# A change to a kernel

A Trainium2 kernel in Tile for eight cores. Each change is traced through the code before it is run; then its result is given, and at the end why.

## The inputs

From the reference program:

~~~python
D_MODEL = 2048
BATCH = 1
SEQ = 256
DEPTH = 2
CHUNK = 64
EPS = 1e-6
N_EVEN = (DEPTH + 1) // 2
N_ODD = DEPTH // 2
GMLP_BLOCK = 128
A_HEADS = 8
A_HEAD_DIM = D_MODEL // 2 // A_HEADS
D_A = A_HEADS * A_HEAD_DIM
POOL_WINDOWS = (2, 4, 8, 16)
B_GROUPS = len(POOL_WINDOWS)
B_GROUP_DIM = D_MODEL // 2 // B_GROUPS
D_B = B_GROUPS * B_GROUP_DIM
C_HEADS = 16
Q_LORA = 512
KV_LORA = 512
NOPE_DIM = 128
ROPE_DIM = 64
V_DIM = 128
ROPE_THETA = 10000.0
Q_BLOCK = 128
D_FF = -(-8 * D_MODEL // (3 * 256)) * 256
kernel_name = "hybrid_gmlp_pool_mla_stream_trunk"
_drawn_inputs = setup_float32
def setup_float32(seed: int = 0) -> dict:
    key = jax.random.key(0)
    ks = jax.random.split(key, 24)
    f32 = jnp.float32
    def w(k, shape, fan_in):
        return jax.random.normal(k, shape, f32) * (fan_in ** -0.5)
    def gain(k, shape):
        return 1.0 + 0.05 * jax.random.normal(k, shape, f32)
    return {
        'x': jax.random.normal(ks[0], (BATCH, SEQ, D_MODEL), f32),
        'g_mix': gain(ks[1], (DEPTH, D_MODEL)),
        'g_ffn': gain(ks[2], (DEPTH, D_MODEL)),
        'g_final': gain(ks[3], (D_MODEL,)),
        'w_in_ab': w(ks[4], (N_EVEN, D_MODEL, 2 * D_A + D_B), D_MODEL),
        'g_v': gain(ks[5], (N_EVEN, D_A)),
        'w_s': w(ks[6], (N_EVEN, A_HEADS, GMLP_BLOCK, GMLP_BLOCK), GMLP_BLOCK),
        'b_s': 1.0 + 0.1 * jax.random.normal(ks[7], (N_EVEN, A_HEADS, GMLP_BLOCK), f32),
        'w_pool': w(ks[8], (N_EVEN, B_GROUPS, B_GROUP_DIM, B_GROUP_DIM), B_GROUP_DIM),
        'pool_scale': 1.0 + 0.1 * jax.random.normal(ks[9], (N_EVEN, D_B), f32),
        'w_out_ab': w(ks[10], (N_EVEN, D_A + D_B, D_MODEL), D_A + D_B),
        'w_in_c': w(ks[11], (N_ODD, D_MODEL, Q_LORA + KV_LORA + ROPE_DIM), D_MODEL),
        'g_cq': gain(ks[12], (N_ODD, Q_LORA)),
        'g_ckv': gain(ks[13], (N_ODD, KV_LORA)),
        'w_uq': w(ks[14], (N_ODD, Q_LORA, C_HEADS * (NOPE_DIM + ROPE_DIM)), Q_LORA),
        'w_ukv': w(ks[15], (N_ODD, KV_LORA, C_HEADS * (NOPE_DIM + V_DIM)), KV_LORA),
        'w_out_c': w(ks[16], (N_ODD, C_HEADS * V_DIM, D_MODEL), C_HEADS * V_DIM),
        'w_gate': w(ks[17], (DEPTH, D_MODEL, D_FF), D_MODEL),
        'w_up': w(ks[18], (DEPTH, D_MODEL, D_FF), D_MODEL),
        'w_down': w(ks[19], (DEPTH, D_FF, D_MODEL), D_FF),
    }
def setup_float32(seed=0):
    import zlib
    import numpy as np
    out = dict(_drawn_inputs(seed))
    spreads = {}
    factors = {'g_v': 3.106, 'g_cq': 8.0, 'g_ckv': 6.845}
    for name, (base, spread) in spreads.items():
        noise = np.random.default_rng([zlib.crc32(name.encode()), seed]).standard_normal(out[name].shape)
        drawn = base * np.exp(spread * noise) if base else spread * noise
        out[name] = __import__('jax').numpy.asarray(drawn.astype(out[name].dtype))
    for name, factor in factors.items():
        out[name] = (out[name] * factor).astype(out[name].dtype)
    return out
def setup_inputs():
    return {k: jnp.asarray(v).astype(jnp.bfloat16) for k, v in setup_float32(0).items()}
~~~

## The kernel

This version passes the check below.

~~~python
import numpy as np
from contextlib import ExitStack
from concourse import mybir
import concourse.bass as bass
from concourse.libnrt import PhysicalAddress, get_dma_mask_from_physical, logical_to_physical_core_id
BF = mybir.dt.bfloat16
HF = mybir.dt.float16
F32 = mybir.dt.float32
ALU = mybir.AluOpType
ACTF = mybir.ActivationFunctionType
AX = mybir.AxisListType
BACKLOG = 2.6
NSEM = 37
A8 = ("core_a", "core_b", "hbm")
GROUPS = [list(range(8))]
EPS = 1e-6
WINDOWS = (2, 4, 8, 16)
def input_shard_spec():
    return {
        "g_ffn": (None, A8),
        "g_final": (A8,),
        "g_v": (None, A8),
        "w_s": (None, A8, None, None),
        "b_s": (None, A8, None),
        "w_pool": (None, ("core_a", "core_b"), None, "hbm"),
        "pool_scale": (None, A8),
        "w_out_ab": (None, None, A8),
        "w_uq": (None, None, A8),
        "w_ukv": (None, None, A8),
        "w_out_c": (None, None, A8),
        "w_gate": (None, None, A8),
        "w_up": (None, None, A8),
    }
def band_table():
    t = np.arange(256)
    out = np.zeros((4, 128, 384), np.float16)
    for g, win in enumerate(WINDOWS):
        b = np.zeros((256, 256), np.float32)
        for tt in t:
            cnt = min(tt + 1, win)
            b[max(0, tt - win + 1):tt + 1, tt] = 1.0 / cnt
            b[tt, tt] -= 1.0
        out[g, :, 0:256] = b[0:128, :]
        out[g, :, 256:384] = b[128:256, 128:256]
    return out
def rope_table():
    pos = np.arange(256, dtype=np.float32)
    inv = (10000.0 ** (-np.arange(0, 64, 2, dtype=np.float32) / 64)).astype(np.float32)
    ang = inv[:, None] * pos[None, :]
    c, s = np.cos(ang), np.sin(ang)
    cos = np.concatenate([c, c, c, c], 0)
    sin = np.concatenate([-s, s, -s, s], 0)
    key = np.stack([np.concatenate([c, c], 0).T.reshape(2, 128, 64), np.concatenate([-s, s], 0).T.reshape(2, 128, 64)], 2)
    key = key.transpose(1, 0, 2, 3).reshape(128, 256)
    return np.concatenate([cos, sin, key], 1).astype(np.float32)
def kernel(tc, ins, outs):
    nc = tc.nc
    out = outs[0]
    ET = mybir.EngineType
    es = ExitStack()
    with es:
        W = es.enter_context(tc.sbuf_pool(name="w", bufs=1))
        C = es.enter_context(tc.sbuf_pool(name="c", bufs=1))
        T = es.enter_context(tc.sbuf_pool(name="t", bufs=2))
        P = es.enter_context(tc.psum_pool(name="p", bufs=1))
        es.enter_context(tc.manual_schedule(engines={ET.PE, ET.SP, ET.Pool, ET.DVE, ET.Activation}))
        band_d = nc.inline_tensor(band_table().reshape(4 * 128, 384), name="bandtab")
        rope_d = nc.inline_tensor(rope_table(), name="ropetab")
        eye_d = nc.inline_tensor(np.eye(128, dtype=np.float32), name="eyetab")
        def gup(nm, dt=F32):
            return P.tile([128, 512 if dt == F32 else 1024], dt, name=nm, tag="gu", bufs=6)
        def sm(nm, dt=F32):
            return P.tile([128, 512 if dt == F32 else 1024], dt, name=nm, tag="sm", bufs=2)
        SYNC = mybir.DependencyInfo(mybir.DependencyClass.Sync, mybir.DependencyReason.DATA)
        queue = []
        def ld(o, i, cost, limit=BACKLOG, after=None):
            d = nc.sync.dma_start(out=o, in_=i)
            if after is not None:
                tc.add_manual_dep(d.ins, after.ins.name, SYNC)
            queue.append((d, cost))
            total = 0.0
            for prev, c in reversed(queue):
                total += c
                if total > limit:
                    if prev is not d:
                        tc.add_manual_dep(d.ins, prev.ins.name, SYNC)
                    break
            return d
        w8 = W.tile([128, 16, 256], BF, name="xinw", tag="w_oc")
        xtw = W.tile([128, 2, 16, 128], HF, name="xtw", tag="wd0")
        xt = [xtw[:, b] for b in range(2)]
        xin = w8[:].rearrange("p k n -> p (k n)").rearrange("p (b f) -> p b f", b=2)
        eye = C.tile([128, 128], F32, name="eye")
        eyeb = C.tile([128, 128], BF, name="eyeb")
        gm = C.tile([16, 128], BF, name="gm")
        gr = C.tile([16, 128], BF, name="gr")
        gf = C.tile([128, 32], F32, name="gf")
        nc.sync.dma_start(out=eye[:], in_=eye_d[:, :])
        nc.scalar.dma_start(out=gm[:], in_=ins["g_mix"][0].rearrange("(j p) -> j p", p=128))
        ld(xin[:, 0, :], ins["x"][0, 0:128, :], 1.45, 99)
        nc.scalar.dma_start(out=xin[:, 1, :], in_=ins["x"][0, 128:256, :])
        pid = nc.sync.partition_id()
        G_MIX1, G_FFN, G_V, G_POOL, G_C = 16, 18, 22, 23, 24
        s1 = W.tile([128, 24 * 512], BF, name="s1", tag="s1")
        w_in = s1[:, 0:8192].rearrange("p (k n) -> p k n", k=16)
        w_oab = s1[:, 8192:12288].rearrange("p (k n) -> p k n", k=16)
        winab = ins["w_in_ab"][0].rearrange("(k p) n -> p k n", p=128)
        for kk in range(0, 16, 8):
            ld(w_in[:, kk:kk + 8, 256:384], winab[:, kk:kk + 8, bass.ds(1024 + pid * 128, 128)], 1.46, 99)
        ws_in = C.tile([128, 128], BF, name="ws_in")
        band = C.tile([128, 384], HF, name="band")
        wp = C.tile([128, 2, 128], BF, name="wp")
        bsb = C.tile([128, 128], BF, name="bsb")
        xown = C.tile([128, 2, 256], BF, name="xown")
        small = [
            lambda: nc.sync.dma_start(out=ws_in[:], in_=ins["w_s"][0, 0]),
            lambda: nc.sync.dma_start(out=band[:], in_=band_d[bass.ds((pid // 2) * 128, 128), :]),
            lambda: nc.sync.dma_start(out=wp[:], in_=ins["w_pool"][0, 0].rearrange("(k p) n -> p k n", p=128)),
            lambda: nc.sync.dma_start(out=gr[0:2, :], in_=ins["g_mix"][1, bass.ds(pid * 256, 256)].rearrange("(j p) -> j p", p=128)),
        ]
        for kk in range(0, 16, 8):
            ld(w_in[:, kk:kk + 8, 0:256], winab[:, kk:kk + 8, bass.ds(2048 + (pid // 2) * 256, 256)], 1.57, 5.0)
            small[kk // 4]()
            small[kk // 4 + 1]()
        ld(w_in[:, 0:8, 384:512], winab[:, 0:8, bass.ds(pid * 128, 128)], 1.46, 5.0)
        nc.sync.dma_start(out=bsb[:], in_=ins["b_s"][0, 0:1, :].to_broadcast([128, 128]))
        ld(w_in[:, 8:16, 384:512], winab[:, 8:16, bass.ds(pid * 128, 128)], 1.46, 5.0)
        ld(xown[:], ins["x"][0, :, bass.ds(pid * 256, 256)].rearrange("(b p) f -> p b f", p=128), 0.3)
        oab4 = ins["w_out_ab"][0].rearrange("(k p) n -> p k n", p=128)
        for kk in (8, 12, 0, 4):
            ld(w_oab[:, kk:kk + 4, :], oab4[:, kk:kk + 4, :], 0.8, 5.0)
        def load_gu(layer, after=None):
            wg = W.tile([128, 16, 704], BF, name=f"wg{layer}", tag="wg")
            wu = W.tile([128, 16, 704], BF, name=f"wu{layer}", tag="wu")
            g4 = ins["w_gate"][layer].rearrange("(k p) n -> p k n", p=128)
            u4 = ins["w_up"][layer].rearrange("(k p) n -> p k n", p=128)
            for kt in range(16):
                limit = BACKLOG if kt > 6 else 2.2 if layer == 0 else 1.2
                ld(wg[:, kt, :], g4[:, kt, :], 0.55, limit, after=after if layer == 1 and kt == 5 else None)
                ld(wu[:, kt, :], u4[:, kt, :], 0.55, limit)
            return wg, wu
        def load_wd(layer, wd):
            src = ins["w_down"][layer].rearrange("(r f) n -> r f n", r=8)[:, :, bass.ds(pid * 256, 256)]
            for i in range(5):
                for h in range(2):
                    r = 2 * i + h
                    ld(wd[:, 4 + 8 * i + 4 * h:8 + 8 * i + 4 * h, :], src[4 * h:4 * h + 4, 128 * i:128 * i + 128, :].rearrange("r p n -> p r n"), 0.8)
                    if r < 8:
                        ld(wd[16 * r:16 * r + 16, 0:4, :], src[r, 640:704, :].rearrange("(p q) n -> p q n", q=4), 0.1)
        zero = C.tile([128, 256], BF, name="zero")
        nc.vector.memset(zero[:], 0.0)
        wcount = [0]
        def warm(n):
            wcount[0] += 1
            pw = sm(f"warm{wcount[0]}")
            for i in range(n):
                nc.tensor.matmul(pw[:, 0:256], zero[:, 0:128], zero[:], start=i == 0, stop=i == n - 1, skip_group_check=True)
        warm(16)
        nc.scalar.preload_act_table(ACTF.Gelu_apprx_tanh)
        nc.vector.tensor_copy(eyeb[:], eye[:])
        pgr = sm("pgr", BF)
        nc.tensor.transpose(pgr[:, 0:16], gm[:], eyeb[0:16, 0:16])
        nc.vector.tensor_copy(gf[:, 0:16], pgr[:, 0:16])
        stats = []
        for i in range(2):
            st = C.tile([128, 2, 128], F32, name=f"stat{i}")
            nc.gpsimd.memset(st[:], 0.0)
            if i == 0:
                nc.gpsimd.memset(st[32:33], 1.0)
            stats.append(st)
        qr = [C.tile([128, 256], HF, name=f"qr{h}") for h in range(2)]
        for h in range(2):
            nc.gpsimd.memset(qr[h][:], 0.0)
        xa = [C.tile([128, 16, 128], HF, name=f"xa{b}") for b in range(2)]
        xb = [C.tile([128, 16, 128], HF, name=f"xb{b}", tag=f"xb{b}") for b in range(2)]
        act = [[C.tile([128, 8, 2, 128], HF, name=f"act{b}{i}") for i in range(2)] for b in range(2)]
        act4 = C.tile([128, 8, 256], HF, name="act4")
        at = C.tile([128, 4, 256], HF, name="at_tail")
        a8 = act[0][0][:].rearrange("p r j t -> p r (j t)")
        y8 = act[0][1][:].rearrange("p r j t -> p r (j t)")
        ob8 = act[1]
        cbuf = [act4[:, :, b * 128:b * 128 + 128] for b in range(2)]
        vst = C.tile([128, 8, 2], F32, name="vst")
        fst = [C.tile([128, 8, 1], F32, name=f"fst{b}") for b in range(2)]
        BK = lambda b: slice(b * 128, b * 128 + 128)
        cur = {}
        def open_cc(n, shared):
            cm = tc.collective(replica_groups=GROUPS, shared_outs=shared, sems=n)
            cur["cm"] = cm
            cur["cc"] = cm.__enter__()
            cur["i"] = 0
        def close_cc():
            cur["cm"].__exit__(None, None, None)
        open_cc(NSEM, [t[:] for t in (*xa, *xb, at, *act[0], *act[1], act4, vst, *fst, stats[0], stats[1])])
        nc.gpsimd.dma_start(out=gr[2:6, :], in_=ins["g_ffn"][:, :].rearrange("l (j p) -> (l j) p", p=128))
        nc.gpsimd.dma_start(out=gr[6:7, :], in_=ins["g_v"][:, :])
        nc.gpsimd.dma_start(out=gr[7:8, :], in_=ins["pool_scale"][:, :])
        nc.gpsimd.dma_start(out=gr[8:12, :], in_=ins["g_cq"][0].rearrange("(k p) -> k p", p=128))
        nc.gpsimd.dma_start(out=gr[12:16, :], in_=ins["g_ckv"][0].rearrange("(k p) -> k p", p=128))
        epst = C.tile([128, 1], F32, name="epst")
        nc.gpsimd.memset(epst[:], EPS)
        onesf = C.tile([128, 128], F32, name="onesf")
        nc.gpsimd.memset(onesf[:], 1.0)
        onesb = C.tile([128, 128], BF, name="onesb")
        nc.gpsimd.memset(onesb[:], 1.0)
        onesD = C.tile([128, 1], F32, name="onesD")
        nc.gpsimd.memset(onesD[:], 1.0 / 2048)
        SM2 = 192.0
        ind = C.tile([128, 130], F32, name="ind")
        nc.gpsimd.memset(ind[:], 0.0)
        nc.gpsimd.memset(ind[0:16, 1:130], 1.0 / 512)
        nc.gpsimd.memset(ind[0:12, 1:130], 0.0)
        nc.gpsimd.memset(ind[0:12, 0:1], SM2 / 512)
        nc.gpsimd.memset(ind[0:8, 1:130], EPS / 2048)
        nc.gpsimd.memset(ind[0:8, 0:1], EPS * SM2 / 2048)
        nc.gpsimd.memset(ind[32:33, 1:130], EPS * EPS)
        nc.gpsimd.memset(ind[32:33, 0:1], EPS * EPS * SM2)
        ind8 = C.tile([128, 1], F32, name="ind8")
        nc.gpsimd.memset(ind8[:], 0.0)
        nc.gpsimd.memset(ind8[0:8, :], 1.0 / 2048)
        negt = C.tile([128, 64], BF, name="negt")
        nc.gpsimd.memset(negt[:], 0.0)
        nc.gpsimd.memset(negt[0:1, :], -1.0e30)
        indm = C.tile([128, 128], BF, name="indm")
        nc.gpsimd.memset(indm[:], 0.0)
        nc.gpsimd.memset(indm[0:1, 0:64], 1.0)
        def ag(dst, src, pat="R p f -> S p R f", **kw):
            cc = cur["cc"]
            s = cc.sems[cur["i"]]
            cur["i"] += 1
            n = cc.remote_dma_broadcast_einops(dst, src, remote_sem=s, repeat=pat, **kw)
            cc.wait_inc(s, n, acquire=[dst])
        STAT = "R p f -> S (R p) f"
        def mm(o, l, r, st, sp):
            nc.tensor.matmul(o, l, r, start=st, stop=sp, skip_group_check=True)
        newton = [0]
        def rsqrt_dve(o, ms, n, scale=1.0):
            newton[0] += 1
            xx = C.tile([128, n], F32, name=f"nwx{newton[0]}", tag=f"nwx{n}", bufs=2)
            ii = C.tile([128, n], mybir.dt.int32, name=f"nwi{newton[0]}", tag=f"nwi{n}", bufs=2)
            yy = C.tile([128, n], F32, name=f"nwy{newton[0]}", tag=f"nwy{n}", bufs=2)
            nc.vector.tensor_scalar(xx[:], ms, scale, EPS, ALU.mult, ALU.add)
            nc.vector.tensor_single_scalar(ii[:], xx[:].bitcast(mybir.dt.int32), 1, op=ALU.logical_shift_right)
            nc.vector.tensor_scalar(o.bitcast(mybir.dt.int32), ii[:], -1.0, float(0x5f1ffff9), ALU.mult, ALU.add)
            for c0, c1 in ((0.703952253, 0.703952253 * 2.38924456), (0.5, 1.5)):
                nc.vector.tensor_mul(yy[:], o, o)
                nc.vector.scalar_tensor_tensor(yy[:], yy[:], -c0, xx[:], ALU.mult, ALU.mult)
                nc.vector.scalar_tensor_tensor(o, yy[:], c1, o, ALU.add, ALU.mult)
        def rsqrt_ln(o, ms, bias=None):
            nc.scalar.activation(o, ms, ACTF.Ln, bias=epst[:, 0:1] if bias is None else bias)
            nc.scalar.activation(o, o, ACTF.Exp, scale=-0.5)
        def send_stat(sqs, stat, b, nm, row0=0):
            ps = sm("ss_" + nm)
            for j, s in enumerate(sqs):
                mm(ps[:, 0:128], onesb[:], s, j == 0, j == len(sqs) - 1)
            row = T.tile([1, 128], F32, name="row_" + nm, tag="row")
            nc.vector.tensor_copy(row[:], ps[0:1, 0:128])
            ag(stat[row0:row0 + 8, b, :], row[:], STAT)
        def diag_row(cols, nm):
            n = len(cols)
            pr = sm("row_" + nm)
            for b, col in enumerate(cols):
                dg = T.tile([128, 128], F32, name=f"dg_{nm}{b}", tag="dg", bufs=2)
                nc.vector.tensor_scalar_mul(dg[:], eye[:], col)
                mm(pr[:, BK(b)], onesf[:], dg[:], b == 0, b == n - 1)
            rs = C.tile([128, n * 128], F32, name="rsr_" + nm, tag=f"rsr{n}", bufs=4 // n)
            nc.scalar.copy(rs[:], pr[:, 0:n * 128])
            return rs
        def stat_col(stat, b, nm):
            ps = sm("col_" + nm)
            mm(ps[:, 0:1], stat[:, b, :], onesD[:], True, True)
            rc = C.tile([128, 1], F32, name="rc_" + nm)
            return ps, rc
        xss = C.tile([128, 2], F32, name="xss")
        sqx = W.tile([128, 2048], BF, name="sqx", tag="wmix")
        for b in range(2):
            if b == 0:
                nc.scalar.activation(sqx[:], xin[:, b, :], ACTF.Square, accum_out=xss[:, b:b + 1])
            for q in range(2):
                ptx = gup(f"ptx{b}{q}", BF)
                for k in range(8):
                    kt = 8 * q + k
                    nc.tensor.transpose(ptx[:, BK(k)], xin[:, b, kt * 128:kt * 128 + 128], eyeb[:])
                if b == 1 and q == 1:
                    for k in range(4, 8):
                        nc.scalar.activation(xt[b][:, 8 + k, :], ptx[:, BK(k)], ACTF.Copy, scale=gf[:, 8 + k:9 + k])
                for k in range(0, 4 if b == 1 and q == 1 else 8, 4):
                    kt = 8 * q + k
                    nc.vector.tensor_mul(xt[b][:, kt:kt + 4, :], ptx[:, k * 128:k * 128 + 512].rearrange("p (k t) -> p k t", k=4), gf[:, kt:kt + 4].unsqueeze(2).to_broadcast([128, 4, 128]))
        nc.scalar.activation(sqx[:], xin[:, 1, :], ACTF.Square, accum_out=xss[:, 1:2])
        rsc = C.tile([128, 2], F32, name="rsc")
        rsqrt_dve(rsc[:], xss[:], 2, 1.0 / 2048)
        pv_ = gup("pvv")
        for b in range(2):
            for kt in range(16):
                mm(pv_[:, BK(b)], xt[b][:, kt, :], w_in[:, kt, 256:384], b == 0 and kt == 0, kt == 15)
        vt = C.tile([128, 2, 128], F32, name="vt", tag="sB")
        vh_ = C.tile([128, 2, 128], HF, name="vh_")
        vss = C.tile([128, 2], F32, name="vss")
        vsq = C.tile([128, 2, 128], F32, name="vsq", tag="sE")
        for b in range(2):
            nc.scalar.activation(vt[:, b, :], pv_[:, BK(b)], ACTF.Gelu_apprx_tanh, scale=rsc[:, b:b + 1])
            nc.scalar.activation(vsq[:, b, :], vt[:, b, :], ACTF.Square, accum_out=vss[:, b:b + 1])
        ag(vst[:], vss[:])
        pws = sm("wst", BF)
        nc.tensor.transpose(pws[:, 0:128], ws_in[:], eyeb[:])
        wst = C.tile([128, 128], BF, name="wst")
        nc.vector.tensor_copy(wst[:], pws[:, 0:128])
        nc.vector.memset(wst[64:128, 0:64], 0.0)
        pz = [gup(f"pz{b}") for b in range(2)]
        zt = C.tile([128, 2, 256], HF, name="zt", tag="sG")
        for b in range(2):
            for kt in range(16):
                mm(pz[b][:, 0:256], xt[b][:, kt, :], w_in[:, kt, 0:256], kt == 0, kt == 15)
            if b == 0:
                rsr = diag_row([rsc[:, 0:1], rsc[:, 1:2]], "0")
            nc.vector.tensor_scalar_mul(zt[:, b, :], pz[b][:, 0:256], rsc[:, b:b + 1])
        vs2 = C.tile([128, 2], F32, name="vs2")
        rsv = C.tile([128, 2], F32, name="rsv")
        nc.vector.reduce_sum(vs2[:], vst[:].rearrange("p r b -> p b r"), axis=AX.X)
        rsqrt_dve(rsv[:], vs2[:], 2, 1.0 / 1024)
        pgr2 = sm("pgr2", BF)
        nc.tensor.transpose(pgr2[:, 0:16], gr[:], eyeb[0:16, 0:16])
        nc.scalar.copy(gf[:, 16:32], pgr2[:, 0:16])
        pu = gup("pu")
        def umm(k0):
            for b in range(2):
                for kt in range(k0, k0 + 8):
                    mm(pu[:, BK(b)], w_in[:, kt, 384:512], xt[b][:, kt, :], b == 0 and kt == 0, kt == 15)
        umm(0)
        pd = [gup(f"pd{c}") for c in range(2)]
        dt_ = C.tile([128, 2, 256], HF, name="dt", tag="sH")
        for c in range(2):
            mm(pd[c][:, 0:256], zt[:, 0, c * 128:c * 128 + 128], band[:, 0:256], True, False)
            mm(pd[c][:, 128:256], zt[:, 1, c * 128:c * 128 + 128], band[:, 256:384], False, True)
        nc.scalar.copy(dt_[:, 0, :], pd[0][:, 0:256])
        nc.scalar.copy(dt_[:, 1, :], pd[1][:, 0:256])
        umm(8)
        py = gup("py")
        for c in range(2):
            mm(py[:, 0:256], wp[:, c, :], dt_[:, c, :], c == 0, c == 1)
        for b in range(2):
            nc.vector.tensor_scalar_mul(vh_[:, b, :], vt[:, b, :], rsv[:, b:b + 1])
        yt = T.tile([128, 256], HF, name="yt", tag="ob")
        nc.vector.tensor_scalar_mul(yt[:], py[:, 0:256], gf[:, G_POOL:G_POOL + 1])
        ag(y8, yt[:])
        y_sent = cur["cc"].last_trigger
        u1 = C.tile([128, 256], F32, name="u1", tag="sC")
        ut = C.tile([128, 256], F32, name="ut", tag="sD")
        nc.vector.tensor_mul(u1[:], pu[:, 0:256], rsr[:])
        nc.scalar.activation(ut[:], u1[:], ACTF.Gelu_apprx_tanh)
        nc.scalar.preload_act_table(ACTF.Silu)
        pmix = gup("pmix")
        for b in range(2):
            mm(pmix[:, BK(b)], vh_[:, b, :], wst[:], b == 0, True)
        mg = C.tile([128, 2, 128], F32, name="mg", tag="sE")
        atile = T.tile([128, 256], HF, name="atile", tag="ob")
        nc.vector.scalar_tensor_tensor(mg[:], pmix[:, 0:256].rearrange("p (b t) -> p b t", b=2), gf[:, G_V:G_V + 1], bsb[:].unsqueeze(1).to_broadcast([128, 2, 128]), ALU.mult, ALU.add)
        nc.vector.tensor_mul(atile[:], mg[:].rearrange("p b t -> p (b t)"), ut[:])
        ag(a8, atile[:])
        ptr = sm("xtr", BF)
        res = C.tile([128, 2, 256], F32, name="res0", tag="res", bufs=2)
        resg = C.tile([128, 2, 256], F32, name="resg0", tag="resg", bufs=2)
        for j in range(2):
            for b in range(2):
                nc.tensor.transpose(ptr[:, j * 256 + b * 128:j * 256 + b * 128 + 128], xown[:, b, j * 128:j * 128 + 128], eyeb[:])
        nc.scalar.copy(res[:].rearrange("p j t -> p (j t)"), ptr[:, 0:512])
        for j in range(2):
            nc.gpsimd.tensor_scalar_mul(resg[:, j, :], res[:, j, :], gf[:, G_FFN + j:G_FFN + j + 1])
        wg0, wu0 = load_gu(0, y_sent)
        wd0 = W.tile([128, 6, 2048], BF, name="wd0", tag="wd0")
        for i in range(6):
            n = 128 if i < 5 else 64
            for h in range(2):
                ld(wd0[0:n, i, 1024 * h:1024 * h + 1024], ins["w_down"][0, bass.ds(pid * 704 + 128 * i, n), 1024 * h:1024 * h + 1024], 0.8 if i < 5 else 0.4)
        w_c = W.tile([128, 16, 128], BF, name="w_c")
        w_kr = W.tile([128, 16, 64], BF, name="w_kr")
        winc = ins["w_in_c"][0].rearrange("(k p) n -> p k n", p=128)
        for kk in range(0, 16, 4):
            ld(w_c[:, kk:kk + 4, :], winc[:, kk:kk + 4, bass.ds(pid * 128, 128)], 0.75)
            ld(w_kr[:, kk:kk + 4, :], winc[:, kk:kk + 4, 1024:1088], 0.4)
        w_uq = W.tile([128, 4, 384], BF, name="w_uq")
        for kk in range(0, 4, 2):
            ld(w_uq[:, kk:kk + 2, :], ins["w_uq"][0].rearrange("(k p) n -> p k n", p=128)[:, kk:kk + 2, :], 0.6)
        w_ukv = W.tile([128, 4, 512], BF, name="w_ukv")
        for kk in range(0, 4, 2):
            ld(w_ukv[:, kk:kk + 2, :], ins["w_ukv"][0].rearrange("(k p) n -> p k n", p=128)[:, kk:kk + 2, :], 0.8)
        ropet = C.tile([128, 2, 256], F32, name="ropet")
        ropek = C.tile([128, 2, 2, 64], F32, name="ropek")
        gfin = C.tile([128, 256], BF, name="gfin")
        ld(ropek[:].rearrange("p b a d -> p (b a d)"), rope_d[:, 512:768], 0.4)
        ld(ropet[:].rearrange("p a t -> p (a t)"), rope_d[:, 0:512], 0.8)
        ld(gfin[:], ins["g_final"][:].unsqueeze(0).to_broadcast([128, 256]), 0.2)
        state = {"res": res, "resg": resg}
        def project(late, early, gcol, gnext, dst, nm, mid=None):
            pm = [gup(f"pm{nm}{b}") for b in range(2)]
            res_o, resg_o = state["res"], state["resg"]
            res_n = C.tile([128, 2, 256], F32, name="res" + nm, tag="res", bufs=2)
            resg_n = C.tile([128, 2, 256], F32, name="resg" + nm, tag="resg", bufs=2)
            for b in range(2):
                for n, (w, r) in enumerate(early):
                    for j in range(2):
                        mm(pm[b][:, BK(j)], w[:, BK(j)], r(b), n == 0 and j == 0, False)
            sqs = []
            for b in range(2):
                for n, (w, r) in enumerate(late(b)):
                    if b == 1 and n == 20 and mid is not None:
                        mid(sqs)
                    for j in range(2):
                        mm(pm[b][:, BK(j)], w[:, BK(j)], r(b), n == 0 and j == 0 and not early, n == len(late(b)) - 1)
                pj = pm[b][:, 0:256].rearrange("p (j t) -> p j t", j=2)
                xg = T.tile([128, 2, 128], HF, name=f"xg_{nm}{b}", tag="xg")
                for j in range(2):
                    nc.vector.scalar_tensor_tensor(xg[:, j, :], pj[:, j, :], gf[:, gcol + j:gcol + j + 1], resg_o[:, j, BK(b)], ALU.mult, ALU.add)
                ag(dst[b][:].rearrange("p (r j) t -> p r (j t)", j=2), xg[:].rearrange("p j t -> p (j t)"))
                nc.vector.tensor_add(res_n[:, :, BK(b)], pj, res_o[:, :, BK(b)])
                sq = T.tile([128, 2, 128], BF, name=f"sq_{nm}{b}", tag="sq", bufs=4)
                nc.scalar.activation(sq[:], res_n[:, :, BK(b)], ACTF.Square)
                sqs.append([sq[:, j, :] for j in range(2)])
            def lazy():
                for j in range(2):
                    nc.gpsimd.tensor_scalar_mul(resg_n[:, j, :], res_n[:, j, :], gf[:, gnext + j:gnext + j + 1])
            state["res"], state["resg"], state["lazy"] = res_n, resg_n, lazy
            return sqs
        warm(10)
        sq1 = project(lambda b: [(w_oab[:, r, :], lambda b, r=r: a8[:, r, BK(b)]) for r in range(8)],
                      [(w_oab[:, 8 + r, :], lambda b, r=r: y8[:, r, BK(b)]) for r in range(8)], G_FFN, G_MIX1, xb, "1")
        SPLIT = 10
        acts = {}
        tail_act = C.tile([128, 2, 2, 128], HF, name="tail_act")
        nc.gpsimd.memset(tail_act[64:128, 0], 0.0)
        nc.gpsimd.memset(wd0[64:128, 5, :], 0.0)
        def ffn_up(layer, wg, wu, x2, sqs, stat, nm):
            wmix = W.tile([128, 16, 128], BF, name=f"wmix{layer}", tag="wmix")
            ps = [[gup(f"pg{nm}{b}{i}") for i in range(3)] if b == 0 or layer == 0 else None for b in range(2)]
            def mixcopy(k0, k1):
                nc.vector.tensor_copy(wmix[:, k0:k1, 0:64], wg[:, k0:k1, 640:704])
                nc.vector.tensor_copy(wmix[:, k0:k1, 64:128], wu[:, k0:k1, 640:704])
            def pairmm(b, i, kt):
                o = (i % 2) * 256
                p = ps[b][i // 2]
                x = x2[b][:, kt, :]
                mm(p[:, o:o + 128], wg[:, kt, i * 128:i * 128 + 128], x, kt == 0 and i % 2 == 0, kt == 15)
                mm(p[:, o + 128:o + 256], wu[:, kt, i * 128:i * 128 + 128], x, False, kt == 15)
            def mixmm(b, kt):
                mm(ps[b][2][:, 256:384], wmix[:, kt, :], x2[b][:, kt, :], False, kt == 15)
            def bank(b, i):
                for kt in range(SPLIT, 16):
                    pairmm(b, 2 * i, kt)
                    if i < 2:
                        pairmm(b, 2 * i + 1, kt)
                    else:
                        mixmm(b, kt)
            def finish(b, i, rs):
                p = ps[b][i][:].rearrange("p (a t) -> p a t", a=4)
                tg = T.tile([128, 2, 2, 128], HF, name=f"tg{nm}{b}{i}", tag="tg", bufs=2)
                nc.vector.tensor_mul(tg[:].rearrange("p i g t -> p (i g) t"), p, rs[:].unsqueeze(1).to_broadcast([128, 4, 128]))
                sg = T.tile([128, 2, 128], HF, name=f"sg{nm}{b}{i}", tag="sg", bufs=2)
                nc.scalar.activation(sg[:], tg[:, :, 0, :], ACTF.Silu)
                ta = T.tile([128, 2, 128], HF, name=f"a{nm}{b}{i}", tag="a", bufs=5)
                nc.vector.tensor_mul(ta[:], sg[:], tg[:, :, 1, :])
                out_in = (act[b][i][:].rearrange("p r i t -> p r (i t)"), ta[:].rearrange("p i t -> p (i t)"))
                if layer == 0:
                    acts[b, i] = ta
                else:
                    ag(*out_in)
            def finish_last(rss):
                tm = T.tile([128, 2, 3, 128], HF, name=f"tm{nm}", tag="tm", bufs=1)
                for b in range(2):
                    p = ps[b][2][:, 0:384].rearrange("p (a t) -> p a t", a=3)
                    nc.vector.tensor_mul(tm[:, b], p, rss[b][:].unsqueeze(1).to_broadcast([128, 3, 128]))
                sg = T.tile([128, 2, 128], HF, name=f"sgl{nm}", tag="sg", bufs=2)
                nc.scalar.activation(sg[:], tm[:, :, 0, :], ACTF.Silu)
                ta = T.tile([128, 2, 128], HF, name=f"al{nm}", tag="a", bufs=5)
                nc.vector.tensor_mul(ta[:], sg[:], tm[:, :, 1, :])
                if layer == 0:
                    acts["4"] = ta
                else:
                    ag(act4[:], ta[:].rearrange("p b t -> p (b t)"))
                uu = T.tile([64, 2, 128], HF, name=f"uu{nm}", tag="uu", bufs=1)
                nc.scalar.copy(uu[:], tm[64:128, :, 2, :])
                sgt = T.tile([64, 2, 128], HF, name=f"sgt{nm}", tag="sgt", bufs=1)
                nc.scalar.activation(sgt[:], tm[0:64, :, 2, :], ACTF.Silu)
                tt = tail_act[:, layer] if layer == 0 else tail_act[0:64, layer]
                nc.vector.tensor_mul(tail_act[0:64, layer], sgt[:], uu[:])
                if layer == 0:
                    acts["5"] = tt
                else:
                    ag(at[:], tt.rearrange("p b t -> p (b t)"), "R (p q) f -> S (R p) q f", sizes={"q": 4})
            cols, rss = [], []
            warm(12 if layer == 0 else 10)
            def some(b, k0, k1):
                for kt in range(k0, k1):
                    for i in range(5):
                        pairmm(b, i, kt)
            def norm(b):
                pcol, rc = stat_col(stat, b, f"{nm}{b}")
                if layer == 0:
                    rsqrt_dve(rc[:], pcol[:, 0:1], 1)
                else:
                    rsqrt_ln(rc[:], pcol[:, 0:1])
                cols.append(rc[:])
            if layer == 0:
                some(0, 0, 3)
                send_stat(sqs[0], stat, 0, f"{nm}0")
                some(0, 3, 4)
                some(1, 0, 1)
                send_stat(sqs[1], stat, 1, f"{nm}1")
                state["lazy"]()
                some(1, 1, 4)
                some(0, 4, 7)
                norm(0)
                some(1, 4, 7)
                norm(1)
                some(0, 7, SPLIT)
                rss = [diag_row([c], f"{nm}{n}") for n, c in enumerate(cols)]
                some(1, 7, SPLIT)
            else:
                send_stat(sqs[0], stat, 0, f"{nm}0")
                some(0, 0, 4)
                out_step(1)
                ps[1] = [gup(f"pg{nm}1{i}") for i in range(3)]
                some(0, 4, 7)
                send_stat(sqs[1], stat, 1, f"{nm}1")
                norm(0)
                some(0, 7, SPLIT)
                some(1, 0, 4)
                norm(1)
                some(1, 4, 7)
                rss = [diag_row([c], f"{nm}{n}") for n, c in enumerate(cols)]
                some(1, 7, SPLIT)
            mixcopy(0, SPLIT)
            for b in range(2):
                for kt in range(SPLIT):
                    mixmm(b, kt)
            mixcopy(SPLIT, 16)
            for b, i in ((0, 0), (0, 1), (0, 2), (1, 2), (1, 0), (1, 1)):
                bank(b, i)
                if i < 2:
                    finish(b, i, rss[b])
                elif b == 1:
                    finish_last(rss)
        ffn_up(0, wg0, wu0, xb, sq1, stats[1], "f0")
        nc.scalar.preload_act_table_set("natural_log_exp_and_others")
        def act_tiles(b):
            p01 = [(4 + 8 * (2 * i + e) + r, act[b][i][:, r, e, :]) for i in range(2) for r in range(8) for e in range(2)]
            p4 = [(36 + r, act4[:, r, BK(b)]) for r in range(8)] + [(q, at[:, q, BK(b)]) for q in range(4)]
            return p01 + p4 if b == 0 else p4 + p01
        gsel = C.tile([128, 1], F32, name="gsel")
        vpid = nc.vector.partition_id()
        nc.vector.tensor_copy(gsel[:], gf[:, bass.ds(vpid + G_C, 1)])
        eyeh = C.tile([128, 128], HF, name="eyeh")
        nc.vector.tensor_copy(eyeh[:], eye[:])
        halves = [[act[b][i][:].rearrange("p r j t -> p (r j t)").rearrange("p (j r t) -> p j r t", j=2, r=8) for i in range(2)] for b in range(2)]
        res_o, resg_o = state["res"], state["resg"]
        res_n = C.tile([128, 2, 256], F32, name="res2", tag="res", bufs=2)
        resg_n = C.tile([128, 2, 256], F32, name="resg2", tag="resg", bufs=2)
        sq2 = []
        def partials(b, g):
            j, q = g // 2, 4 * (g % 2)
            recv, send = halves[b]
            p = gup(f"dn{b}{g}")
            for c in range(4):
                f0 = (q + c) * 256 + j * 128
                for k in range(6):
                    r = acts[b, k // 2][:, k % 2, :] if k < 4 else acts[str(k)][:, b, :]
                    mm(p[:, BK(c)], wd0[:, k, f0:f0 + 128], r, c == 0 and k == 0, k == 5)
            dst = send[:, j, q:q + 4, :].rearrange("p r t -> p (r t)")
            if g % 2:
                h = p[:].rearrange("p (r t) -> p r t", r=4)
                nc.vector.tensor_copy(send[:, j, q:q + 2, :], h[:, 0:2])
                nc.scalar.copy(send[:, j, q + 2:q + 4, :], h[:, 2:4])
                cc = cur["cc"]
                sem = cc.sems[cur["i"]]
                cur["i"] += 1
                inc = cc.remote_dma_broadcast_einops(recv[:, j], send[:, j], remote_sem=sem, rearrange="R P S F -> S P R F")
                cc.wait_inc(sem, inc, acquire=[recv[:, j]])
            else:
                nc.scalar.copy(dst, p[:])
        def add_up(b):
            pm = gup(f"pm2{b}")
            recv = halves[b][0]
            for j in range(2):
                for r in range(8):
                    mm(pm[:, BK(j)], eyeh[:], recv[:, j, r, :], j == 0 and r == 0, r == 7)
            pj = pm[:, 0:256].rearrange("p (j t) -> p j t", j=2)
            xg = T.tile([128, 2, 128], HF, name=f"xg_2{b}", tag="xg")
            for j in range(2):
                nc.vector.scalar_tensor_tensor(xg[:, j, :], pj[:, j, :], gf[:, G_MIX1 + j:G_MIX1 + j + 1], resg_o[:, j, BK(b)], ALU.mult, ALU.add)
            ag(xa[b][:].rearrange("p (r j) t -> p r (j t)", j=2), xg[:].rearrange("p j t -> p (j t)"))
            nc.vector.tensor_add(res_n[:, :, BK(b)], pj, res_o[:, :, BK(b)])
            sq = T.tile([128, 2, 128], BF, name=f"sq_2{b}", tag="sq", bufs=4)
            nc.scalar.activation(sq[:], res_n[:, :, BK(b)], ACTF.Square)
            sq2.append([sq[:, j, :] for j in range(2)])
        def lazy2():
            for j in range(2):
                nc.gpsimd.tensor_scalar_mul(resg_n[:, j, :], res_n[:, j, :], gf[:, G_FFN + 2 + j:G_FFN + 3 + j])
        w_qq = W.tile([128, 2, 4, 2, 64], BF, name="w_qq", tag="wmix")
        w_qr, w_qs = w_qq[:, 0], w_qq[:, 1]
        uqh = w_uq[:].rearrange("p k (h n) -> p k h n", h=2)
        def prep_rope_weights():
            nc.vector.tensor_copy(w_qr, uqh[:, :, :, 128:192])
            nc.scalar.copy(w_qs[:, :, :, 0:32], uqh[:, :, :, 160:192])
            nc.scalar.copy(w_qs[:, :, :, 32:64], uqh[:, :, :, 128:160])
        state = {"res": res_n, "resg": resg_n, "lazy": lazy2}
        for g in range(4):
            partials(0, g)
        for g in range(2):
            partials(1, g)
        add_up(0)
        partials(1, 2)
        send_stat(sq2[0], stats[0], 0, "20")
        prep_rope_weights()
        partials(1, 3)
        warm(2)
        pck, pqk, prv, sqc = [None] * 2, [None] * 2, [None] * 2, []
        rc2 = C.tile([128, 2], F32, name="rc2")
        def latent(b):
            pck[b] = gup(f"pck{b}")
            for kt in range(16):
                mm(pck[b][:, 0:128], w_c[:, kt, :], xa[b][:, kt, :], kt == 0, kt == 15)
            ctb = T.tile([128, 128], HF, name=f"ctb{b}", tag="ctb")
            nc.vector.tensor_scalar_mul(ctb[:], pck[b][:, 0:128], gsel[:, 0:1])
            ag(cbuf[b], ctb[:])
            sq = T.tile([128, 128], BF, name=f"sqc{b}", tag="sqc")
            nc.scalar.activation(sq[:], pck[b][:, 0:128], ACTF.Square)
            sqc.append(sq)
        def rope_key(b):
            for kt in range(16):
                mm(pck[b][:, 128:192], xa[b][:, kt, :], w_kr[:, kt, :], False, kt == 15)
        def stream_stat(b):
            pm2 = sm(f"col_2{b}")
            mm(pm2[:, 0:1], stats[0][:, b, :], ind8[:], True, True)
            rsqrt_ln(rc2[:, b:b + 1], pm2[:, 0:1])
        qn = C.tile([128, 2, 256], HF, name="qn", tag="sC")
        kn = C.tile([128, 2, 256], HF, name="kn", tag="sD")
        kr = C.tile([128, 256], HF, name="kr")
        vb = C.tile([128, 2, 256], HF, name="vb", tag="sG")
        rsn = C.tile([128, 2, 130], F32, name="rsn")
        def up_q(b):
            c = cbuf[b]
            pqk[b] = gup(f"pqk{b}")
            for h in range(2):
                for k in range(4):
                    mm(pqk[b][:, 256 * h:256 * h + 128], w_uq[:, k, 192 * h:192 * h + 128], c[:, k, :], k == 0 and h == 0, k == 3)
                for k in range(4):
                    mm(pqk[b][:, 256 * h + 128:256 * h + 256], w_ukv[:, k, 256 * h:256 * h + 128], c[:, 4 + k, :], False, k == 3)
        def up_rv(b):
            c = cbuf[b]
            prv[b] = gup(f"prv{b}")
            for k in range(4):
                mm(prv[b][:, 0:128], w_qr[:, k].rearrange("p h n -> p (h n)"), c[:, k, :], k == 0, k == 3)
            for k in range(4):
                mm(prv[b][:, 128:256], w_qs[:, k].rearrange("p h n -> p (h n)"), c[:, k, :], False, k == 3)
            for k in range(4):
                vv = w_ukv[:, k, :].rearrange("p (h n) -> p h n", h=2)[:, :, 128:256]
                mm(prv[b][:, 256:512], c[:, 4 + k, :], vv, False, k == 3)
        def up_stats(b):
            pms = sm(f"pms{b}")
            mm(pms[:, 0:2], stats[0][:, b, :], ind[:, 0:2], True, True)
            mm(pms[:, 2:130], ind[:, 2:130], stats[0][:, b, :], False, True)
            nc.scalar.activation(rsn[:, b, :], pms[:, 0:130], ACTF.Ln)
            nc.scalar.activation(rsn[:, b, :], rsn[:, b, :], ACTF.Exp, scale=-0.5)
        khs = [None, None]
        def key_rot(b):
            kk = T.tile([128, 3, 64], F32, name=f"kk{b}", tag="tm", bufs=1)
            kh = khs[b] = T.tile([128, 2, 64], HF, name=f"kh{b}", tag="kh", bufs=2)
            p, rc = pck[b][:, 128:192], rc2[:, b:b + 1]
            nc.vector.scalar_tensor_tensor(kk[:, 0, :], p, rc, ropek[:, b, 0, :], ALU.mult, ALU.mult)
            nc.vector.scalar_tensor_tensor(kk[:, 1, 0:32], p[:, 32:64], rc, ropek[:, b, 1, 0:32], ALU.mult, ALU.mult)
            nc.vector.scalar_tensor_tensor(kk[:, 1, 32:64], p[:, 0:32], rc, ropek[:, b, 1, 32:64], ALU.mult, ALU.mult)
            nc.vector.tensor_add(kh[:], kk[:, 0:1, :].to_broadcast([128, 2, 64]), kk[:, 1:2, :].to_broadcast([128, 2, 64]))
        def key_turn(b):
            pkt = sm(f"pkt{b}", HF)
            nc.tensor.transpose(pkt[:, 0:128], khs[b][:].rearrange("p a d -> p (a d)"), eyeh[:])
            nc.scalar.copy(kr[:, BK(b)], pkt[:, 0:128])
        def q_evac(b):
            q4 = pqk[b][:].rearrange("p (h a t) -> p h a t", h=2, a=2)
            nc.scalar.copy(qn[:, :, BK(b)], q4[:, :, 0, :])
        def r_evac(b):
            q12 = T.tile([128, 2, 128], F32, name=f"q12{b}", tag="q12", bufs=1)
            nc.vector.tensor_mul(q12[:], prv[b][:, 0:256].rearrange("p (a t) -> p a t", a=2), ropet[:, :, BK(b)])
            nc.vector.tensor_add(qr[0][0:64, BK(b)], q12[0:64, 0, :], q12[0:64, 1, :])
            nc.gpsimd.tensor_add(qr[1][64:128, BK(b)], q12[64:128, 0, :], q12[64:128, 1, :])
        def v_evac(b):
            nc.scalar.activation(vb[:, b, :], prv[b][:, 256:512], ACTF.Copy, scale=rsn[:, b, 1:2])
        def k_evac(b):
            q4 = pqk[b][:].rearrange("p (h a t) -> p h a t", h=2, a=2)
            nc.vector.tensor_mul(kn[:, :, BK(b)], q4[:, :, 1, :], rsn[:, b, 2:130].unsqueeze(1).to_broadcast([128, 2, 128]))
        mx = C.tile([128, 2, 2], F32, name="mx")
        nm_ = C.tile([128, 2, 2], F32, name="nmx")
        ssum = C.tile([128, 2, 2], F32, name="ssum")
        rinv = C.tile([128, 2, 2], F32, name="rinv")
        pSs = [None, None]
        def scores(b):
            nk = 128 * (b + 1)
            pSs[b] = gup(f"pS{b}")
            for h in range(2):
                o = h * nk
                mm(pSs[b][:, o:o + nk], qn[:, h, BK(b)], kn[:, h, 0:nk], h == 0, False)
                mm(pSs[b][:, o:o + nk], qr[h][:, BK(b)], kr[:, 0:nk], False, False)
                mm(pSs[b][:, o + nk - 64:o + nk], indm[:], negt[:], False, True)
        pts_, pt_ = [None, None], [None, None]
        def softmax_a(b):
            nk = 128 * (b + 1)
            s3 = pSs[b][:, 0:2 * nk].rearrange("p (h k) -> p h k", h=2)
            pt = pt_[b] = T.tile([128, 2, nk], HF, name=f"pt{b}", tag="tg", bufs=2)
            nc.vector.reduce_max(mx[:, b, :], s3, axis=AX.X)
            nc.vector.tensor_scalar(nm_[:, b, :], mx[:, b, :], rsn[:, b, 0:1], -1.0, ALU.mult, ALU.mult)
            for h in range(2):
                nc.scalar.activation(pt[:, h, :], s3[:, h, :], ACTF.Exp, bias=nm_[:, b, h:h + 1], scale=rsn[:, b, 0:1], accum_out=ssum[:, b, h:h + 1])
        def softmax_b(b):
            nb = b + 1
            pts = pts_[b] = T.tile([128, 2, nb, 128], HF, name=f"pts{b}", tag="tg", bufs=2)
            nc.vector.reciprocal(rinv[:, b, :], ssum[:, b, :])
            for h in range(2):
                dg = T.tile([128, 128], HF, name=f"dgp{b}{h}", tag="dgp")
                nc.vector.tensor_scalar_mul(dg[:], eyeh[:], rinv[:, b, h:h + 1])
                pT = sm(f"pT{b}{h}")
                for k in range(nb):
                    mm(pT[:, BK(k)], pt_[b][:, h, BK(k)], dg[:], k == 0, True)
                src = pT[:, 0:nb * 128]
                if h == 0:
                    nc.scalar.copy(pts[:, h].rearrange("p k t -> p (k t)"), src)
                else:
                    nc.vector.tensor_copy(pts[:, h].rearrange("p k t -> p (k t)"), src)
        def attend_b(b):
            po = gup(f"po{b}")
            for h in range(2):
                for k in range(b + 1):
                    mm(po[:, BK(h)], vb[:, k, BK(h)], pts_[b][:, h, k, :], h == 0 and k == 0, k == b)
            ob = T.tile([128, 256], HF, name=f"ob{b}", tag="ob")
            nc.vector.tensor_copy(ob[:], po[:, 0:256])
            ag(ob8[b][:].rearrange("p r h t -> p r (h t)"), ob[:])
        w_oc = W.tile([128, 16, 256], BF, name="w_oc", tag="w_oc")
        oc4 = ins["w_out_c"][0].rearrange("(k p) n -> p k n", p=128)
        for kk in range(0, 16, 4):
            ld(w_oc[:, kk:kk + 4, :], oc4[:, kk:kk + 4, :], 0.8, 1.7)
        wg1, wu1 = load_gu(1)
        s1b = W.tile([128, 24 * 512], BF, name="s1b", tag="s1")
        wd1 = s1b[:, 0:44 * 256].rearrange("p (k n) -> p k n", k=44)
        load_wd(1, wd1)
        latent(0)
        add_up(1)
        send_stat([sqc[0][:]], stats[0], 0, "c0", 8)
        stream_stat(0)
        rope_key(0)
        key_rot(0)
        up_q(0)
        send_stat(sq2[1], stats[0], 1, "21")
        up_stats(0)
        up_rv(0)
        q_evac(0)
        k_evac(0)
        key_turn(0)
        r_evac(0)
        latent(1)
        scores(0)
        softmax_a(0)
        send_stat([sqc[1][:]], stats[0], 1, "c1", 8)
        state["lazy"]()
        rope_key(1)
        stream_stat(1)
        v_evac(0)
        softmax_b(0)
        attend_b(0)
        key_rot(1)
        up_q(1)
        up_stats(1)
        up_rv(1)
        key_turn(1)
        q_evac(1)
        k_evac(1)
        r_evac(1)
        scores(1)
        softmax_a(1)
        res_p, resg_p = state["res"], state["resg"]
        res3 = C.tile([128, 2, 256], F32, name="res3", tag="res", bufs=2)
        pm3, sq3 = [None] * 2, []
        def out_step(b):
            for r in range(8):
                for h in range(2):
                    for j in range(2):
                        mm(pm3[b][:, BK(j)], w_oc[:, 2 * r + h, BK(j)], ob8[b][:, r, h, :], r + h + j == 0, r == 7 and h == 1)
            pj = pm3[b][:, 0:256].rearrange("p (j t) -> p j t", j=2)
            xg = T.tile([128, 2, 128], HF, name=f"xg_3{b}", tag="xg")
            for j in range(2):
                nc.vector.scalar_tensor_tensor(xg[:, j, :], pj[:, j, :], gf[:, G_FFN + 2 + j:G_FFN + 3 + j], resg_p[:, j, BK(b)], ALU.mult, ALU.add)
            ag(xb[b][:].rearrange("p (r j) t -> p r (j t)", j=2), xg[:].rearrange("p j t -> p (j t)"))
            nc.vector.tensor_add(res3[:, :, BK(b)], pj, res_p[:, :, BK(b)])
            sq = T.tile([128, 2, 128], BF, name=f"sq_3{b}", tag="sq", bufs=4)
            nc.scalar.activation(sq[:], res3[:, :, BK(b)], ACTF.Square)
            sq3.append([sq[:, j, :] for j in range(2)])
        pm3[0] = gup("pm30")
        out_step(0)
        softmax_b(1)
        v_evac(1)
        attend_b(1)
        pm3[1] = gup("pm31")
        state["res"] = res3
        ffn_up(1, wg1, wu1, xb, sq3, stats[1], "f1")
        nc.scalar.preload_act_table_set("natural_log_exp_and_others")
        pf = [gup(f"pf{b}") for b in range(2)]
        for b in range(2):
            for j in range(2):
                mm(pf[b][:, BK(j)], state["res"][:, j, BK(b)], eye[:], j == 0, False)
            for n, (kt, r) in enumerate(act_tiles(b)):
                mm(pf[b][:, 0:256], r, wd1[:, kt, :], False, n == 43)
            xo = T.tile([128, 256], HF, name=f"xo{b}", tag="xg")
            fss = C.tile([128, 1], F32, name=f"fss{b}")
            fsq = T.tile([128, 256], F32, name=f"fsq{b}", tag="q12", bufs=1)
            nc.scalar.activation(fsq[:], pf[b][:, 0:256], ACTF.Square, accum_out=fss[:])
            ag(fst[b][:], fss[:])
            nc.vector.tensor_mul(xo[:], pf[b][:, 0:256], gfin[:])
            ag(xa[b][:].rearrange("p (r j) t -> p r (j t)", j=2), xo[:])
            frs = C.tile([128, 1], F32, name=f"frs{b}")
            nc.vector.reduce_sum(frs[:], fst[b][:].rearrange("p r o -> p (r o)"), axis=AX.X)
            nc.scalar.activation(frs[:], frs[:], ACTF.Ln, bias=epst[:, 0:1], scale=1.0 / 2048)
            nc.scalar.activation(frs[:], frs[:], ACTF.Exp, scale=-0.5)
            yo = C.tile([128, 2048], BF, name=f"yo{b}", tag=f"xb{b}")
            xaf = xa[b][:].rearrange("p k t -> p (k t)")
            rows = out[0, b * 128:b * 128 + 128, :]
            nc.vector.tensor_scalar_mul(yo[:, 0:768], xaf[:, 0:768], frs[:])
            nc.sync.dma_start(out=rows[:, 0:768], in_=yo[:, 0:768])
            nc.scalar.activation(yo[:, 1536:2048], xaf[:, 1536:2048], ACTF.Copy, scale=frs[:, 0:1])
            nc.vector.tensor_scalar_mul(yo[:, 768:1536], xaf[:, 768:1536], frs[:])
            nc.scalar.dma_start(out=rows[:, 768:2048], in_=yo[:, 768:2048])
        close_cc()
~~~

## The check

Each version is built for the chip and then run in the instruction-level simulator with its race detector on. The run must end, and the outputs must be finite and agree with the reference within bounds. A version can fail by a data race, a semaphore race, a deadlock, NaN or inf, wrong values, a read of memory that it has not written, or a refusal by the build. The simulator fills memory that was never written with NaN and refuses most reads of bytes that still belong to an earlier tile. Tile gives a tile its slot at its first write; tiles of one tag take their slots in the order in which the code first writes them, while other ready work may be reordered; a deadlock over slots is found when the kernel is built. The race detector takes semaphore waits and drains, with what follows from them, as order. Queue order serves between TensorE's matmuls and transposes, except in the row-tile case below; on another engine it does not order a compute instruction's write after an earlier compute instruction's read, whatever the distance. It also counts as data races, when nothing orders them, two engines on one PSUM bank and 32-partition quadrant, reads included; two matmuls from different row tiles of one tiling mode into one bank and quadrant; and two Pool instructions in which different Q7 cores both read or both write the same 16 partitions, the cores being counted from each operand's start partition. A wait on an engine's compute instruction covers its earlier compute instructions. Most reads of SBUF or PSUM bytes last written under another tensor's name are refused, padding included.

## Change 1, to the kernel above

~~~diff
--- before.py
+++ after.py
@@ -567,16 +567,14 @@
                     mm(p[:, BK(c)], wd0[:, k, f0:f0 + 128], r, c == 0 and k == 0, k == 5)
             dst = send[:, j, q:q + 4, :].rearrange("p r t -> p (r t)")
             if g % 2:
-                h = p[:].rearrange("p (r t) -> p r t", r=4)
-                nc.vector.tensor_copy(send[:, j, q:q + 2, :], h[:, 0:2])
-                nc.scalar.copy(send[:, j, q + 2:q + 4, :], h[:, 2:4])
+                nc.scalar.copy(dst, p[:])
                 cc = cur["cc"]
                 sem = cc.sems[cur["i"]]
                 cur["i"] += 1
                 inc = cc.remote_dma_broadcast_einops(recv[:, j], send[:, j], remote_sem=sem, rearrange="R P S F -> S P R F")
                 cc.wait_inc(sem, inc, acquire=[recv[:, j]])
             else:
-                nc.scalar.copy(dst, p[:])
+                nc.vector.tensor_copy(dst, p[:])
         def add_up(b):
             pm = gup(f"pm2{b}")
             recv = halves[b][0]
@@ -630,7 +628,7 @@
                 mm(pck[b][:, 128:192], xa[b][:, kt, :], w_kr[:, kt, :], False, kt == 15)
         def stream_stat(b):
             pm2 = sm(f"col_2{b}")
-            mm(pm2[:, 0:1], stats[0][:, b, :], ind8[:], True, True)
+            mm(pm2[:, 0:1], stats[0][0:8, b, :], ind8[0:8, :], True, True)
             rsqrt_ln(rc2[:, b:b + 1], pm2[:, 0:1])
         qn = C.tile([128, 2, 256], HF, name="qn", tag="sC")
         kn = C.tile([128, 2, 256], HF, name="kn", tag="sD")
@@ -741,11 +739,13 @@
         wd1 = s1b[:, 0:44 * 256].rearrange("p (k n) -> p k n", k=44)
         load_wd(1, wd1)
         latent(0)
+        stream_stat(0)
+        warm(3)
+        send_stat([sqc[0][:]], stats[0], 0, "c0", 8)
         add_up(1)
-        send_stat([sqc[0][:]], stats[0], 0, "c0", 8)
-        stream_stat(0)
         rope_key(0)
         key_rot(0)
+        warm(4)
         up_q(0)
         send_stat(sq2[1], stats[0], 1, "21")
         up_stats(0)
@@ -757,14 +757,15 @@
         latent(1)
         scores(0)
         softmax_a(0)
+        rope_key(1)
+        stream_stat(1)
         send_stat([sqc[1][:]], stats[0], 1, "c1", 8)
         state["lazy"]()
-        rope_key(1)
-        stream_stat(1)
+        key_rot(1)
         v_evac(0)
+        warm(3)
         softmax_b(0)
         attend_b(0)
-        key_rot(1)
         up_q(1)
         up_stats(1)
         up_rv(1)
~~~

### Trace

1. The diff, hunk by hunk.
 - `partials`: for odd g, one `nc.scalar.copy(dst, p[:])` replaces a DVE/ACT split. For even g, the copy moves from ACT to DVE. It touches `gu` banks and `send` in `act[b][1]`.
 - `stream_stat`: the operands shrink to `stats[0][0:8, b, :]` and `ind8[0:8, :]`, into an `sm` bank.
 - Block 0: `stream_stat(0)`, a new `warm(3)` and the c0 `send_stat` now precede `add_up(1)`; `warm(4)` is added before `up_q(0)`.
 - Block 1: `rope_key(1)` and `stream_stat(1)` precede the c1 send, `key_rot(1)` moves ahead of `v_evac(0)`, and a `warm(3)` is added before `softmax_b(0)`.

2. Does every byte of `send` still get written before the remote DMA? At g=0, j=0 and q=0, so DVE writes `send[:, 0, 0:4]`. At g=1, q=4, so ACT writes `send[:, 0, 4:8]`, and the broadcast of `send[:, 0]` follows. g=2 and g=3 repeat this for j=1. All 8 slots are covered, and the DMA follows both writes in code, so Tile orders it after both engines. Each bank `p` now has one reader, fewer than before. Source and destination are both 512 columns, fp32 PSUM to fp16 SBUF, which DVE and ACT may both do.

3. Does the K=8 matmul give the same value? `nc.gpsimd.memset(ind8[:], 0.0)` and then `ind8[0:8, :]` = 1/2048 leave rows 8 to 127 contributing zero. Rows 0:8 of block 0 come from `send_stat(sq2[0], stats[0], 0, "20")` and those of block 1 from "21". Both precede their reads in code. The operands start at partition 0, the stationary is [8,128] and the output [128,1], which is legal.

4. Can a K=8 row tile collide with full-height matmuls in an `sm` bank? The `sm` tiles are first written in the order ss_20, warm(2), col_20, warm(3), ss_c0, warm(4), ss_21, pms0, pkt0, col_21, ss_c1, warm(3), pT00, pT01. The tile that takes col_20's slot next waits for ACT's Ln of col_20, and the one that takes col_21's slot next waits for that column's Ln. Each handover after a K=8 write passes through a reader's semaphore, and the K=8 operands start at partition 0 as those of the full-height matmuls do, so queue order across row tiles is never relied on.

5. Does the early `stream_stat(0)` race with remote c0 writes? Those land in `stat[row0:row0 + 8, b, :]` with row0=8, partitions 8:16. The read now stops at partition 8, so another core's early c0 write is disjoint. The same holds for block 1 and c1. `up_stats` still reads all rows, after both sends in code.

6. A subtler cross-core question concerns `attend_b(0)`, which writes remotely into `act[1][0]`, the buffer `add_up(1)` reads as `recv`. The c0 send used to follow `add_up(1)` on PE; now it precedes it, so c0's arrival no longer proves the peers have finished that read. Another chain exists: `latent(1)` reads `xa[1]`, which each peer sends from `xg`, computed from `pm` after all its `add_up(1)` matmuls. `latent(1)` precedes `scores(0)` and `attend_b(0)`. Arrival of `xa[1]` from all eight cores closes the hazard.

7. Do waits cycle? `stream_stat(0)` needs only "20", sent before `partials(1, 3)`. `add_up(1)` needs partials already sent. `stream_stat(1)` needs "21", sent before `up_stats(0)`. The order is identical on every core, and each `ag` still takes one fresh semaphore of 37.

8. Bank `pck1`: `latent(1)` sets start only at kt=0, columns 0:128. Per the Trainium skill's PSUM page, that clears the bits for the bank, so `rope_key(1)` with start False overwrites columns 128:192. Its sharing with the DVE and ACT reads of columns 0:128 is serialized by Tile. The `warm` banks are different ones.

9. `key_rot(1)` reads `rc2[:, 1:2]` and `pck[1][:, 128:192]`, both written just above it. Tag `tm` has one buffer; kk1 waits for kk0, whose last reader is the kh0 add. Tag `gu` keeps its order: pck0, pm21, pqk0, prv0, pck1, pS0, then po0; pck0's slot is already released by `key_rot(0)`. Tags `row`, `tg` and `sq` also keep their order. The added warms read only `zero`, set by memset at the start.

10. Weighing: no fault was found. The riskiest new access is `stream_stat(0)` ahead of the c0 send, closed by `stats[0][0:8, b, :]`; the lost c0 ordering is covered by the `xa[1]` exchange. The forecast is a pass.

Verdict before the run: it passes the check (chance of passing: 88 in 100).

### Result

The version passed the check.

## Why change 1 passed

A near version failed with a data race:

~~~text
concourse.bass_interp.WorkerRaceCondition: Worker process crashed during simulation: 1 (exit code 1), 2 (exit code 1), 3 (exit code 1), 4 (exit code 1), 5 (exit code 1), 6 (exit code 1), 7 (exit code 1), 8 (exit code 1)
Worker 1 raised bass_rust.RaceCondition: Multi-core race on stat0_167: prior op issued by core 5, current op issued by core 0 (detected on core 0)
READ(stat0_167) without proper synchronization with prior op WRITE(stat0_167) that updates collective_14_88 to 2, but this READ only waited on collective_14_88 >= 0.
[cut]
~~~

From that version to this one:

~~~diff
--- before.py
+++ after.py
@@ -629,5 +629,5 @@
         def stream_stat(b):
             pm2 = sm(f"col_2{b}")
-            mm(pm2[:, 0:1], stats[0][:, b, :], ind8[:], True, True)
+            mm(pm2[:, 0:1], stats[0][0:8, b, :], ind8[0:8, :], True, True)
             rsqrt_ln(rc2[:, b:b + 1], pm2[:, 0:1])
         qn = C.tile([128, 2, 256], HF, name="qn", tag="sC")
~~~

The weakest place is `stream_stat(0)`, now issued before `send_stat([sqc[0][:]], stats[0], 0, "c0", 8)`, and `stream_stat(1)`, now before the c1 send. By the settled rule, `cc.wait_inc` executes nothing here; this core's later accesses to the `acquire` buffer wait for the count, its earlier ones do not. A read placed before the c0 `ag` therefore gets no wait for peers' c0 pushes, which can already land in rows 8:16 of `stats[0]`.

The line that keeps it right is `mm(pm2[:, 0:1], stats[0][0:8, b, :], ind8[0:8, :], True, True)`: the read ends where the rows written from `row0=8` begin. Rows 0:8 come from the "20" and "21" sends, both declared earlier, so that wait exists. Dropping rows 8:128 loses nothing, since `ind8` is zero there.

The near version differs only in this line and reads all rows. Its message shows core 0 reading `stat0_167` after waiting only for `>= 0`, against core 5's write that brings the semaphore to 2, one sender's push. The write is the c0 or c1 push: of the pushes only those two write `stats[0]` from row 8 up, and the repair drops only those rows from the read. In the kernel before the change, each full read stood after its own block's c0 or c1 send in code, so the declared count protected it.

On a chip. No chip run of this version is shown, and a pass in the simulator leaves that open.

The trace in hindsight. The forecast was right. Step 5 decided it: it found the early read, the rows 8:16 written by peers, and the new bound of 8, and the near version's failure confirms that hazard.

Step 2 is partly false: "Each bank `p` now has one reader, fewer than before" holds for odd g only, which had two readers; even g had one, `nc.scalar.copy(dst, p[:])`, and still has one.

Recounted and holding: step 4's first-write order of the `sm` tiles, step 6's chain through `xa[1]`, step 9's order of the `gu` tiles, with `po0` the seventh from `pck0`. The pass settles for the simulator the K=8 row-tile doubt of step 4 and the reuse of `act[1][0]` in step 6.

To carry over. When a read of a buffer that peers push into is moved ahead of the `wait_inc` that covers a later push, check that it reads no bytes which that push writes, or that another exchange orders the push after the read, and that the pushes it does need are declared before it.
